# A change to a kernel

A Trainium2 kernel in raw Bass for eight cores. Each change is traced through the code before it is run; then its result is given, and at the end why.

## The inputs

From the reference program:

~~~python
D_MODEL = 1024
BATCH = 4
SEQ = 8192
DEPTH = 1
N_META = 16
GLA_HEADS = 4
GLA_DK = D_MODEL // 2
GLA_DV = D_MODEL
GLA_DKH = GLA_DK // GLA_HEADS
GLA_DVH = GLA_DV // GLA_HEADS
GLA_RANK = 16
GATE_TAU = 16.0
CHUNK = 64
META_PAD = CHUNK - N_META
CONF_CH = D_MODEL
CONF_K = 31
D_FF = 2816
FFN_K = 3
IN_WIDTHS = (GLA_DK, GLA_DK, GLA_DV, GLA_DV, GLA_RANK, 2 * CONF_CH, D_MODEL, D_MODEL)
N_IN = sum(IN_WIDTHS)
RMS_EPS = 1e-6
LN_EPS = 1e-5
def setup_inputs(seed: int = 0) -> dict:
    key = jax.random.key(seed)
    ks = jax.random.split(key, 24)
    nrm = lambda k, shape, s: jax.random.normal(k, shape, jnp.float32) * s
    return {
        "x": nrm(ks[0], (BATCH, SEQ, D_MODEL), 1.0),
        "meta_tokens": nrm(ks[1], (N_META, D_MODEL), 1.0),
        "norm_mix_g": 1.0 + nrm(ks[2], (DEPTH, D_MODEL), 0.02),
        "w_in": nrm(ks[3], (DEPTH, D_MODEL, N_IN), D_MODEL ** -0.5),
        "w_alpha_up": nrm(ks[4], (DEPTH, GLA_RANK, GLA_DK), GLA_RANK ** -0.5),
        "b_alpha": nrm(ks[5], (DEPTH, GLA_DK), 0.1),
        "gla_norm_g": 1.0 + nrm(ks[6], (DEPTH, GLA_DV), 0.02),
        "w_gla_o": nrm(ks[7], (DEPTH, GLA_DV, D_MODEL), GLA_DV ** -0.5),
        "conf_dw_w": nrm(ks[8], (DEPTH, CONF_K, CONF_CH), CONF_K ** -0.5),
        "conf_dw_b": nrm(ks[9], (DEPTH, CONF_CH), 0.02),
        "conf_ln_g": 1.0 + nrm(ks[10], (DEPTH, CONF_CH), 0.02),
        "conf_ln_b": nrm(ks[11], (DEPTH, CONF_CH), 0.02),
        "w_conf_o": nrm(ks[12], (DEPTH, CONF_CH, D_MODEL), CONF_CH ** -0.5),
        "w_out": nrm(ks[13], (DEPTH, D_MODEL, D_MODEL), D_MODEL ** -0.5),
        "norm_ffn_g": 1.0 + nrm(ks[14], (DEPTH, D_MODEL), 0.02),
        "w_up": nrm(ks[15], (DEPTH, D_MODEL, 2 * D_FF), D_MODEL ** -0.5),
        "ffn_dw_w": nrm(ks[16], (DEPTH, FFN_K, D_FF), FFN_K ** -0.5),
        "ffn_dw_b": nrm(ks[17], (DEPTH, D_FF), 0.02),
        "w_down": nrm(ks[18], (DEPTH, D_FF, D_MODEL), D_FF ** -0.5),
        "final_norm_g": 1.0 + nrm(ks[19], (D_MODEL,), 0.02),
    }
~~~

## The kernel

This version passes the check below. Parts that the changes do not touch are left out, as marked.

~~~python
import numpy as np
from contextlib import ExitStack
import concourse.bass as bass
import concourse.mybir as mybir
from concourse.bass_utils import run_bass_kernel_spmd
F32 = mybir.dt.float32
BF16 = mybir.dt.bfloat16
AF = mybir.ActivationFunctionType
ALU = mybir.AluOpType
D = 1024
NB = 3
TTM = NB * 128
DFF = 2816
NFC = DFF // 128
CK = 31
HALO = CK - 1
N_IN = 7184
RMS_EPS = 1e-6
LN_EPS = 1e-5
NSLOT = 5
NPE_TAPS = 29
NPSUM = 8
PB = 4
PT = PB * 128
R_FG, R_G1, R_GG, R_CB, R_LG, R_LB, R_G2, R_CW, R_BA, R_FF = 0, 1, 2, 3, 4, 5, 6, 7, 38, 39
NROW = 64
class Bank:
    def __init__(self, b, n):
        self.b = b
        self.n = n
class Banks:
    def __init__(self):
        self.nxt = 0
        self.held = set()
        self.count = [0] * NPSUM
        self.at = {}
    def take(self, *name, hold=False):
        while self.nxt in self.held:
            self.nxt = (self.nxt + 1) % NPSUM
        b = self.nxt
        self.nxt = (b + 1) % NPSUM
        if hold:
            self.held.add(b)
        u = Bank(b, self.count[b])
        self.count[b] += 1
        self.at[name] = u
        return u
    def free(self, u):
        self.held.discard(u.b)
def build_program(npre_blocks, nfull_blocks):
    nc = bass.Bass("TRN2", target_bir_lowering=False)
    dt = lambda name, shape, dtype, kind: nc.dram_tensor(name, shape, dtype, kind=kind).ap()
# ... lines 53 to 73 left out
    def ws_piece(W, c0, ncols=256):
        return (W[:, c0:c0 + ncols].rearrange("(k p) j -> p k j", p=128), 8, ncols)
    def as_piece(W, k0, nk, c0):
        return (W[k0 * 128:(k0 + nk) * 128, c0:c0 + 512].rearrange("(k p) j -> p k j", p=128), nk, 512)
    def add(name, spec):
        pid[name] = len(pieces)
        pieces.append(spec)
# ... lines 81 to 111 left out
    NP = len(pieces)
    wsc = nc.dram_tensor("wsc", [NP, 128, 2048], BF16, kind="Internal").ap()
# ... lines 114 to 118 left out
    NPT = npre_blocks // PB
    NFULL = nfull_blocks // NB
    v_names = [('v', g, kh) for g in range(2) for kh in range(2)]
    order = [pid[n] for n in v_names] + [pid[n] for _ in range(NFULL) for n in full_names]
    with ExitStack() as stack:
        sb = lambda name, shape, dtype: stack.enter_context(nc.sbuf_tensor(name, shape, dtype))
        sem = lambda name: stack.enter_context(nc.semaphore(name))
# ... lines 126 to 128 left out
        S32 = sb("S32", [128, 4, 256], F32)
        Sbf = sb("Sbf", [128, 4, 256], BF16)
# ... lines 131 to 134 left out
        identf = sb("identf_s", [128, 128], F32)
        maskt = sb("maskt", [128, 128], F32)
        mask4 = sb("mask4", [128, 512], BF16)
        onesb = sb("onesb", [128, 128], BF16)
        wau = sb("wau", [16, 512], BF16)
        rmask = sb("rmask", [128, TTM], F32)
        st_ss = sb("st_ss", [128, 16], F32)
        st_l = sb("st_l", [128, 16], F32)
        st_r = sb("st_r", [128, 16], F32)
        wsl = [sb(f"wsl{i}", [128, 2048], BF16) for i in range(NSLOT)]
        with ExitStack() as pre:
            psbuf = lambda name, shape, dtype: pre.enter_context(nc.sbuf_tensor(name, shape, dtype))
            px = [psbuf(f"px{i}", [128, PB, D], F32) for i in range(2)]
            pxn = [psbuf(f"pxn{i}", [128, PB, D], BF16) for i in range(4)]
            pF = psbuf("pF", [128, 8, PT], BF16)
            pwk = psbuf("pwk", [128, 2, 8, 256], BF16)
            pwa = psbuf("pwa", [128, 8, 16], BF16)
            M32 = psbuf("M32", [128, 4, D], F32)
            pkt = psbuf("pkt", [128, 4, PT], BF16)
# ... lines 154 to 164 left out
        a_e = sb("a_e", [128, 3, TTM], F32)
        a_B = sb("a_B", [128, 2, TTM], F32)
        ebt = sb("ebt", [128, 4, TTM], F32)
        enbt = sb("enbt", [128, 4, TTM], F32)
        vt = sb("vt", [128, NB, D], BF16)
        rs = sb("rs", [128, NB, D], BF16)
        cbuf = sb("cbuf", [128, 8, HALO + TTM], BF16)
        sg1 = sb("sg1", [128, 8, TTM], BF16)
        sg2 = sb("sg2", [128, 8, TTM], BF16)
        Sdec = sb("Sdec", [128, 2, 256], F32)
        kTs = sb("kTs", [128, 2, 512], BF16)
        sTs = sb("sTs", [128, 2, 512], BF16)
        junk = sb("junk", [128, 256], BF16)
        mtmp = sb("mtmp", [128, 2, TTM], F32)
        ybf = sb("ybf", [128, 2, TTM], BF16)
        ysq = sb("ysq", [128, 2, TTM], BF16)
        diagR = sb("diagR", [128, 8 * NPE_TAPS, 128], BF16)
        psb = [stack.enter_context(nc.psum_tensor(f"ps{i}", [128, 512], F32)) for i in range(NPSUM)]
        filled = [sem(f"filled{i}") for i in range(NPSUM)]
# ... lines 184 to 213 left out
        rstd_done = sem("rstd_done")
        xn_done = sem("xn_done")
        og_done = sem("og_done")
        sp_exp = sem("sp_exp")
        sp_ln = sem("sp_ln")
        scan_done = sem("scan_done")
        eb_done = sem("eb_done")
        enb_done = sem("enb_done")
        sig_done = sem("sig_done")
        Sdec_done = sem("Sdec_done")
        S_done = sem("S_done")
        Sbf_done = sem("Sbf_done")
        gss_done = sem("gss_done")
        tap_done = sem("tap_done")
        halo_done = sem("halo_done")
        stats_read = sem("stats_read")
        mu_done = sem("mu_done")
        var_done = sem("var_done")
        lnv_done = sem("lnv_done")
# ... lines 233 to 242 left out
        P = Banks()
        U = P.at
        piece_free = []
        def actT(m):
            if m < 8:
                return sg1[:, m, :]
            if m < 16:
                return sg2[:, m - 8, :]
            if m < 20:
                return qt[:, m - 16, :]
            return kt[:, m - 20, :]
        def y32(c):
            return enbt[:, c, :] if c < 4 else ebt[:, c - 4, :]
        def cv(c, r_):
            return colv[:, c, r_:r_ + 1]
        def ffv(m, v_):
            s_, c = divmod(m, 8)
            return cv(c, R_FF + v_ * 3 + s_)
# ... lines 261 to 271 left out
        CST = 16 * (1 + len(vrows))
        def full(*name):
            u = U[name]
            return filled[u.b], u.n + 1
        def empty(*name):
            u = U[name]
            return drained[u.b], u.n + 1
        def S_new(blk, h):
            return (S_done, 2 * blk + h // 2 + 1) if h % 2 == 0 else empty('dS', blk, h // 2)
        def prefix_over():
            return full('S', 3)
        def tensor_program(pe):
            seq = {'i': 0}
            def piece(name):
                i = seq['i']
                assert order[i] == pid[name], (name, i)
                seq['i'] = i + 1
                _, k, j = pieces[pid[name]]
                pe.wait_ge(piece_in[i % NSLOT], 16 * (i // NSLOT + 1))
                return wsl[i % NSLOT][:, 0:k * j].rearrange("p (k j) -> p k j", k=k)
            def take(*name, hold=False):
                u = P.take(*name, hold=hold)
                if u.n:
                    pe.wait_ge(drained[u.b], u.n)
                return u
            def wait_drained(*name):
                u = U[name]
                pe.wait_ge(drained[u.b], u.n + 1)
            def ws_matmul(u, wp, jc, src, TT):
                for k in range(8):
                    ins = pe.matmul(psb[u.b][:, 0:TT], wp[:, k, jc * 128:(jc + 1) * 128], src[:, k, 0:TT],
                                    start=(k == 0), stop=(k == 7))
                ins.then_inc(filled[u.b], 1)
            def ws_piece_done(u):
                piece_free.append((filled[u.b], u.n + 1))
# ... lines 307 to 331 left out
            def transposes(tag, g, nb, ready):
                pe.wait_ge(*ready)
                for cp in range(4):
                    u = take(tag, g, cp)
                    pst = psb[u.b][:, :].bitcast(BF16)
                    for c in (2 * cp, 2 * cp + 1):
                        for b in range(nb):
                            o_ = (c % 2) * TTM + b * 128
                            ins = pe.transpose(pst[:, o_:o_ + 128], xn[:, b, c * 128:(c + 1) * 128], identb[:, :])
                    ins.then_inc(filled[u.b], 1)
# ... lines 342 to 362 left out
            def v_proj(g, nb):
                for gg in range(2):
                    as_group(('v', g, gg), gg, [('v', gg, 0), ('v', gg, 1)], lambda kc, b: Fm[0][:, kc, :], nb, [4, 4])
            def kT_block(g, b):
                blk = NB * g + b
                u = take('kT', blk)
                pst = psb[u.b][:, :].bitcast(BF16)
                if b == 0:
                    for h in range(4):
                        wait_drained('k', g, h)
                for h in range(4):
                    ins = pe.transpose(pst[:, h * 128:(h + 1) * 128], kt[:, h, b * 128:(b + 1) * 128], identb[:, :])
                ins.then_inc(filled[u.b], 1)
            def state_block(g, b):
                blk = NB * g + b
                for hp in range(2):
                    u = take('dS', blk, hp)
                    if hp == 0:
                        wait_drained('kT', blk)
                        wait_drained('v', g, 0, b)
                        wait_drained('v', g, 1, b)
                    for hh in range(2):
                        h = 2 * hp + hh
                        ins = pe.matmul(psb[u.b][:, hh * 256:(hh + 1) * 256], kTs[:, b % 2, h * 128:(h + 1) * 128],
                                        vt[:, b, h * 256:(h + 1) * 256], start=True, stop=True)
                    ins.then_inc(filled[u.b], 1)
# ... lines 389 to 409 left out
            def p_alr(i):
                u = take('palr', i)
                if i == 0:
                    pe.wait_ge(pw_in, 48)
                for cp in range(4):
                    wait_drained('ptr', i, cp)
                for k in range(8):
                    ins = pe.matmul(psb[u.b][0:16, :], pwa[:, k, :], pF[:, k, :], start=(k == 0), stop=(k == 7))
                ins.then_inc(filled[u.b], 1)
            def p_z(i):
                if i == 0:
                    pe.wait_ge(wau_in, 16)
                wait_drained('palr', i)
                for h in range(4):
                    u = take('pz', i, h)
                    pe.matmul(psb[u.b][:, :], wau[:, h * 128:(h + 1) * 128], palr[:, :],
                              start=True, stop=True).then_inc(filled[u.b], 1)
            def p_k(i):
                for h in range(4):
                    u = take('pk', i, h)
                    for k in range(8):
                        ins = pe.matmul(psb[u.b][:, :], pwk[:, h // 2, k, (h % 2) * 128:(h % 2 + 1) * 128], pF[:, k, :],
                                        start=(k == 0), stop=(k == 7))
                    ins.then_inc(filled[u.b], 1)
            def p_kT(i):
                for h in range(4):
                    wait_drained('pk', i, h)
                for b in range(PB):
                    u = take('pkT', i, b)
                    pst = psb[u.b][:, :].bitcast(BF16)
                    for h in range(4):
                        ins = pe.transpose(pst[:, h * 128:(h + 1) * 128], pkt[:, h, b * 128:(b + 1) * 128], identb[:, :])
                    ins.then_inc(filled[u.b], 1)
            def p_M(i, half):
                if half == 0:
                    for b in range(PB):
                        wait_drained('pkT', i, b)
                for h in (2 * half, 2 * half + 1):
                    for n_ in range(2):
                        u = take('pM', i, h, n_)
                        for b in range(PB):
                            ins = pe.matmul(psb[u.b][:, :], pkT[:, b, h * 128:(h + 1) * 128],
                                            pxn[i % 4][:, b, n_ * 512:(n_ + 1) * 512], start=(b == 0), stop=(b == PB - 1))
                        ins.then_inc(filled[u.b], 1)
# ... lines 454 to 490 left out
            def head_transposes(ti):
                transposes('tru', ti, NB, (xn_done, 2 * NB * ti + NB))
            for ti in range(NFULL):
                g = ti
                TT = TTM
# ... lines 496 to 523 left out
                def gla_scores(b):
                    sl = slice(b * 128, (b + 1) * 128)
                    u = take('sc', g, b)
                    if b == 0:
                        for h in range(4):
                            wait_drained('k', g, h)
                            wait_drained('q', g, h)
                    for h in range(4):
                        ins = pe.matmul(psb[u.b][:, h * 128:(h + 1) * 128], kt[:, h, sl], qt[:, h, sl],
                                        start=True, stop=True)
                    ins.then_inc(filled[u.b], 1)
# ... lines 535 to 555 left out
                def stats_mm(c):
                    wait_drained('cv', g, c)
                    ins = pe.matmul(psb[um.b][:, 0:TT], onesb[:, :], ybf[:, c % 2, 0:TT], start=(c == 0), stop=(c == 7))
                    if c == 7:
                        ins.then_inc(filled[um.b], 1)
                    ins = pe.matmul(psb[uq.b][:, 0:TT], onesb[:, :], ysq[:, c % 2, 0:TT], start=(c == 0), stop=(c == 7))
                    if c == 7:
                        ins.then_inc(filled[uq.b], 1)
                    else:
                        ins.then_inc(stats_read, 1)
                def conv(c):
                    u = take('cv', g, c)
                    wait_drained('c1', g, c)
                    for j in range(NPE_TAPS):
                        ins = pe.matmul(psb[u.b][:, 0:TT], diagR[:, c * NPE_TAPS + j, :], cbuf[:, c, j:j + TT],
                                        start=(j == 0), stop=(j == NPE_TAPS - 1))
                    ins.then_inc(filled[u.b], 1)
                    if c >= 1:
                        stats_mm(c - 1)
# ... lines 575 to 615 left out
                def mg_src(kc, b):
                    if b == 0:
                        pe.wait_ge(mg_done, 8 * ti + kc + 1)
                    return Fm[1][:, kc, :]
# ... lines 620 to 641 left out
                def act_src(kc, b):
                    if b == 0:
                        wait_drained('ub', g, kc)
                    return actT(kc)
# ... lines 646 to 648 left out
        def scalar_program(act):
            n = {'ss': 0, 'ln': 0, 'rstd': 0}
            def rstd_chain(ncols, dim, eps, c0=0):
                act.activation(out=st_l[:, c0:c0 + ncols], in_=st_ss[:, c0:c0 + ncols], func=AF.Ln, scale=1.0 / dim,
                               bias=eps)._wait_ge(ss_done, n['ss']).then_inc(ln_done, 1)
                n['ln'] += 1
                act.activation(out=st_r[:, c0:c0 + ncols], in_=st_l[:, c0:c0 + ncols], func=AF.Exp,
                               scale=-0.5)._wait_ge(ln_done, n['ln']).then_inc(rstd_done, 1)
                n['rstd'] += 1
            def squares(hbuf, junk_of, nb, ready):
                for b in range(nb):
                    row_in = ready(b)
                    act.activation(out=junk_of(b), in_=hbuf[:, b, :], func=AF.Square,
                                   accum_out=st_ss[:, b:b + 1])._wait_ge(*row_in).then_inc(ss_done, 1)
                    n['ss'] += 1
            def scale_rows(hbuf, nb):
                for b in range(nb):
                    act.activation(out=xn[:, b, :], in_=hbuf[:, b, :], func=AF.Copy, scale=st_r[:, b:b + 1])._wait_ge(
                        rstd_done, n['rstd']).then_inc(xn_done, 1)
            def evict_transposes(tag, g, nb, grow, dst):
                n_ = nb * 128
                for cp in (0, 2):
                    u = U[tag, g, cp]
                    pst = psb[u.b][:, :].bitcast(BF16)
                    act.activation(out=dst[:, 2 * cp, 0:n_], in_=pst[:, 0:n_], func=AF.Copy,
                                   scale=cv(2 * cp, grow))._wait_ge(*full(tag, g, cp))
                    act.activation(out=dst[:, 2 * cp + 1, 0:n_], in_=pst[:, TTM:TTM + n_], func=AF.Copy,
                                   scale=cv(2 * cp + 1, grow)).then_inc(drained[u.b], 1)
            def alpha(g, TT, nb, every):
# ... lines 678 to 680 left out
                for h in range(4):
# ... lines 682 to 688 left out
                    if every:
                        act.activation(out=ebt[:, h, 0:TT], in_=a_B[:, h % 2, 0:TT], func=AF.Exp,
                                       scale=-1.0 / 16)._wait_ge(scan_done, 4 * g + h + 1).then_inc(eb_done, 1)
                    else:
                        for b in range(nb):
# ... lines 694 to 696 left out
                            if b == 0:
                                ins._wait_ge(scan_done, 4 * g + h + 1)
                        ins.then_inc(eb_done, 1)
                    act.activation(out=enbt[:, h, 0:TT], in_=a_B[:, h % 2, 0:TT], func=AF.Exp,
                                   scale=1.0 / 16).then_inc(enb_done, 1)
            def kT_evict(g, b):
                blk = NB * g + b
                u = U['kT', blk]
                if blk >= 2:
                    act.wait_ge(*full('dS', blk - 2, 1))
                act.activation(out=kTs[:, b % 2, :], in_=psb[u.b][:, :].bitcast(BF16)[:, 0:512],
                               func=AF.Copy)._wait_ge(*full('kT', blk)).then_inc(drained[u.b], 1)
            act.wait_ge(cst_in, CST)
            act.activation(out=identb[:, :], in_=identf[:, :], func=AF.Copy).then_inc(identb_done, 1)
            act.wait_ge(negb_done, 1)
            def p_squares(i, bs):
                for b in bs:
                    if b == 0:
                        if i >= 4:
                            act.wait_ge(*full('pM', i - 4, 3, 1))
                        act.wait_ge(px_in[i % 2], 16 * (i // 2 + 1))
                    c_ = 4 * (i % 2) + b
                    act.activation(out=pxn[i % 4][:, b, :], in_=px[i % 2][:, b, :], func=AF.Square,
                                   accum_out=st_ss[:, c_:c_ + 1]).then_inc(ss_done, 1)
                    n['ss'] += 1
            def p_rstd(i):
                if i >= 2:
                    act.wait_ge(pxn_done, PB * (i - 1))
                rstd_chain(PB, D, RMS_EPS, 4 * (i % 2))
            def p_softplus(i):
                for h in range(4):
                    u = U['pz', i, h]
                    if i:
                        act.wait_ge(*empty('pk', i - 1, h))
                    act.activation(out=pae[:, h, :], in_=psb[u.b][:, :], func=AF.Exp, scale=-1.0,
                                   bias=negb[:, h:h + 1])._wait_ge(*full('pz', i, h)).then_inc(drained[u.b], 1)
                    act.activation(out=pae[:, h, :], in_=pae[:, h, :], func=AF.Ln,
                                   bias=1.0)._wait_ge(*empty('pz', i, h)).then_inc(psp_ln, 1)
            def p_weights(i):
                for h in range(4):
                    act.activation(out=pae[:, h, :], in_=pcum[:, h, :], func=AF.Exp, scale=1.0 / 16,
                                   bias=pnb[:, i % 2, h:h + 1])._wait_ge(pnb_done, i + 1).then_inc(pw_done, 1)
            def p_evict_transposes(i):
                for cp in (0, 2):
                    u = U['ptr', i, cp]
                    pst = psb[u.b][:, :].bitcast(BF16)
                    act.activation(out=pF[:, 2 * cp, :], in_=pst[:, 0:PT], func=AF.Copy,
                                   scale=cv(2 * cp, R_G1))._wait_ge(*full('ptr', i, cp))
                    act.activation(out=pF[:, 2 * cp + 1, :], in_=pst[:, PT:2 * PT], func=AF.Copy,
                                   scale=cv(2 * cp + 1, R_G1)).then_inc(drained[u.b], 1)
            def p_evict_alr(i):
                u = U['palr', i]
                act.activation(out=palr[:, :], in_=psb[u.b][0:16, :],
                               func=AF.Copy)._wait_ge(*full('palr', i)).then_inc(drained[u.b], 1)
            def p_evict_kT(i):
                for b in range(PB):
                    u = U['pkT', i, b]
                    act.activation(out=pkT[:, b, :], in_=psb[u.b][:, :].bitcast(BF16)[:, 0:512],
                                   func=AF.Copy)._wait_ge(*full('pkT', i, b)).then_inc(drained[u.b], 1)
            def head_norm(ti):
                g = ti
                H = hb[g % 2]
                def ready(b):
                    if b == 0 and ti:
                        act.wait_ge(*full('tru2', g - 1, 3))
                    return x_in[g % 2], 16 * (g // 2 + 1)
                squares(H, lambda b: xn[:, b, :], NB, ready)
                rstd_chain(NB, D, RMS_EPS)
                scale_rows(H, NB)
# ... lines 766 to 785 left out
            for h in range(4):
                u = U['S', h]
                act.activation(out=Sbf[:, h, :], in_=psb[u.b][:, 0:256],
                               func=AF.Copy)._wait_ge(*full('S', h)).then_inc(Sbf0_done, 1)
            for ti in range(NFULL):
                g = ti
                TT = TTM
                H = hb[g % 2]
                alpha(g, TT, NB, True)
                for gg in range(2):
                    for b in range(NB):
                        u = U['v', g, gg, b]
                        act.activation(out=vt[:, b, gg * 512:(gg + 1) * 512], in_=psb[u.b][:, 0:512],
                                       func=AF.Copy)._wait_ge(*full('v', g, gg, b)).then_inc(drained[u.b], 1)
                for gg in range(2):
                    for b in range(NB):
# ... lines 802 to 804 left out
                for c in range(8):
                    u = U['c2', g, c]
                    if c >= 2:
                        act.wait_ge(*empty('c1', g, c - 2))
                    act.activation(out=a_B[:, c % 2, 0:TT], in_=psb[u.b][:, 0:TT],
                                   func=AF.Sigmoid)._wait_ge(*full('c2', g, c)).then_inc(drained[u.b], 1)
                for nm, sg in (('gg', sg1), ('gc', sg2)):
                    for c in range(8):
                        u = U[nm, g, c]
                        act.activation(out=sg[:, c, 0:TT], in_=psb[u.b][:, 0:TT],
                                       func=AF.Sigmoid)._wait_ge(*full(nm, g, c)).then_inc(drained[u.b], 1)
                def gla_norm(b):
                    blk = NB * g + b
                    for h in range(4):
                        if h % 2 == 0:
                            act.wait_ge(*full('o', blk, h // 2))
                        act.activation(out=Sbf[:, h, :], in_=S32[:, h, :],
                                       func=AF.Copy)._wait_ge(*S_new(blk, h)).then_inc(Sbf_done, 1)
                    for h in range(4):
                        u = U['o', blk, h // 2]
                        ins = act.activation(out=junk[:, :], in_=psb[u.b][:, (h % 2) * 256:(h % 2 + 1) * 256],
                                             func=AF.Square, accum_out=st_ss[:, h:h + 1])
                        ins._wait_ge(ss_done, n['ss']).then_inc(ss_done, 1)
                        n['ss'] += 1
                    if b:
                        act.wait_ge(*empty('o', blk - 1, 1))
                    rstd_chain(4, 256, RMS_EPS)
                def conv_evict(c):
                    u = U['cv', g, c]
                    act.activation(out=y32(c)[:, 0:TT], in_=psb[u.b][:, 0:TT], func=AF.Identity,
                                   bias=cv(c, R_CB))._wait_ge(tap_done, (CK - NPE_TAPS) * (8 * ti + c + 1))
                    if c >= 2:
                        act.wait_ge(stats_read, 7 * ti + c - 1)
                    act.activation(out=ybf[:, c % 2, 0:TT], in_=psb[u.b][:, 0:TT], func=AF.Identity, bias=cv(c, R_CB))
                    act.activation(out=ysq[:, c % 2, 0:TT], in_=psb[u.b][:, 0:TT], func=AF.Square,
                                   bias=cv(c, R_CB)).then_inc(drained[u.b], 1)
                kT_evict(g, 0)
                kT_evict(g, 1)
                gla_norm(0)
# ... lines 844 to 854 left out
                act.activation(out=a_e[:, 0, 0:TT], in_=psb[um.b][:, 0:TT],
                               func=AF.Copy)._wait_ge(*full('mean', g)).then_inc(mu_done, 1)
                act.activation(out=a_e[:, 2, 0:TT], in_=a_e[:, 1, 0:TT], func=AF.Ln,
                               bias=LN_EPS)._wait_ge(var_done, ti + 1).then_inc(lnv_done, 1)
                act.activation(out=psb[um.b][:, 0:TT], in_=a_e[:, 2, 0:TT], func=AF.Exp,
                               scale=-0.5)._wait_ge(lnv_done, ti + 1).then_inc(lrstd_done, 1)
                for c in range(8):
                    z_ = (z_done, 7 * ti + c + 1) if c < 7 else empty('msq', g)
                    act.activation(out=Fm[0][:, c, 0:TT], in_=mtmp[:, c % 2, 0:TT], func=AF.Silu, scale=cv(c, R_LG),
                                   bias=cv(c, R_LB))._wait_ge(*z_).then_inc(sc_done, 1)
                def ready2(b):
                    return empty('wo', g, 1, b)
# ... lines 867 to 872 left out
                def ff_tap2(m):
                    if NFC * ti + m >= 3:
                        act.wait_ge(silu_done, NFC * ti + m - 2)
                    act.activation(out=a_e[:, m % 3, 0:TT], in_=psb[U['ua', g, m].b][:, 2:2 + TT], func=AF.Identity,
                                   scale=ffv(m, 2), bias=ffv(m, 3))._wait_ge(*full('ua', g, m)).then_inc(tap2_done, 1)
                def ff_silu(m):
                    if m >= 2:
                        act.wait_ge(*empty('ub', g, m - 2))
                    act.activation(out=a_B[:, m % 2, 0:TT], in_=a_e[:, m % 3, 0:TT],
                                   func=AF.Silu)._wait_ge(*empty('ua', g, m)).then_inc(silu_done, 1)
                ff_tap2(0)
                for m in range(NFC):
# ... lines 885 to 893 left out
        def vector_program(dve):
            n = {'rstd': 0}
            dve.memset(vecs[0:NROW, 0, :], 0.0).then_inc(rows_zero, 1)
            dve.memset(onesb[:, :], 1.0 / D)
            dve.memset(rmask[:, :], 1.0).then_inc(misc_done, 1)
            dve.wait_ge(misc_done, 1)
            for b in range(NB):
                dve.memset(rmask[:, b * 128:b * 128 + 1], 0.0)
            dve.memset(pone[:, :], 1.0)
            dve.memset(pnb[:, :, :], 0.0)
            dve.memset(Fh[:, :, 0:2], 0.0).then_inc(zeros_done, 1)
            for c in range(8):
                u = U['vec', c]
                dve.tensor_copy(colv[:, c, :], psb[u.b][:, 0:NROW])._wait_ge(*full('vec', c)).then_inc(drained[u.b], 1)
                dve.wait_ge(drained[u.b], u.n + 1)
            dve.tensor_scalar(negb[:, :], colv[:, 0:4, R_BA], -1.0, None, ALU.mult).then_inc(negb_done, 1)
            dve.wait_ge(zeros_done, 1)
            def evict_transposes(tag, g, nb, grow, dst):
                n_ = nb * 128
                for cp in (1, 3):
                    u = U[tag, g, cp]
                    pst = psb[u.b][:, :].bitcast(BF16)
                    dve.tensor_scalar(dst[:, 2 * cp, 0:n_], pst[:, 0:n_], cv(2 * cp, grow), None,
                                      ALU.mult)._wait_ge(*full(tag, g, cp))
                    dve.tensor_scalar(dst[:, 2 * cp + 1, 0:n_], pst[:, TTM:TTM + n_], cv(2 * cp + 1, grow), None,
                                      ALU.mult).then_inc(drained[u.b], 1)
            def scans(g, TT):
                for h in range(4):
                    if 4 * g + h >= 2:
                        dve.wait_ge(enb_done, 4 * g + h - 1)
                    dve.tensor_tensor_scan(a_B[:, h % 2, 0:TT], rmask[:, 0:TT], a_e[:, h % 3, 0:TT], 0.0,
                                           ALU.mult, ALU.add)._wait_ge(sp_ln, 4 * g + h + 1).then_inc(scan_done, 1)
            def k_evict(g, TT):
                for h in range(4):
                    u = U['k', g, h]
                    dve.wait_ge(enb_done, 4 * g + h + 1)
                    dve.tensor_tensor(kt[:, h, 0:TT], psb[u.b][:, 0:TT], enbt[:, h, 0:TT],
                                      ALU.mult)._wait_ge(*full('k', g, h)).then_inc(drained[u.b], 1)
            def state_block(g, b):
                blk = NB * g + b
                for hp in range(2):
                    u = U['dS', blk, hp]
                    dve.wait_ge(*full('dS', blk, hp))
                    for hh in range(2):
                        h = 2 * hp + hh
                        el = ebt[:, h, b * 128 + 127:b * 128 + 128]
                        ins = dve.scalar_tensor_tensor(S32[:, h, :], psb[u.b][:, hh * 256:(hh + 1) * 256], el,
                                                       Sdec[:, h % 2, :], ALU.mult, ALU.add)
                        ins._wait_ge(Sdec_done, 4 * blk + h + 1)
                        if hh == 0:
                            ins.then_inc(S_done, 1)
                        else:
                            ins.then_inc(drained[u.b], 1)
            def p_scans(i):
                for h in range(4):
                    if i:
                        dve.wait_ge(pw_done, 4 * (i - 1) + h + 1)
                    dve.tensor_tensor_scan(pcum[:, h, :], pone[:, :], pae[:, h, :], 0.0, ALU.mult,
                                           ALU.add)._wait_ge(psp_ln, 4 * i + h + 1).then_inc(pscan_done, 1)
                if i:
                    dve.wait_ge(pw_done, 4 * i)
                dve.scalar_tensor_tensor(pnb[:, i % 2, :], pcum[:, :, PT - 1], -1.0 / 16, pnb[:, (i + 1) % 2, :],
                                         ALU.mult, ALU.add)._wait_ge(pscan_done, 4 * i + 4).then_inc(pnb_done, 1)
            def p_gather(i, half):
                for h in (2 * half, 2 * half + 1):
                    for n_ in range(2):
                        u = U['pM', i, h, n_]
                        cols = slice(n_ * 512, (n_ + 1) * 512)
                        if i == 0:
                            ins = dve.tensor_copy(M32[:, h, cols], psb[u.b][:, :])
                        else:
                            to = M32 if i < NPT - 1 else Mb
                            ins = dve.tensor_tensor(to[:, h, cols], psb[u.b][:, :], M32[:, h, cols], ALU.add)
                        ins._wait_ge(*full('pM', i, h, n_)).then_inc(drained[u.b], 1)
            def p_decayed_k(i):
                for h in range(4):
                    u = U['pk', i, h]
                    dve.wait_ge(pw_done, 4 * i + h + 1)
                    dve.tensor_tensor(pkt[:, h, :], psb[u.b][:, :], pae[:, h, :],
                                      ALU.mult)._wait_ge(*full('pk', i, h)).then_inc(drained[u.b], 1)
            def p_evict_transposes(i):
                for cp in (1, 3):
                    u = U['ptr', i, cp]
                    pst = psb[u.b][:, :].bitcast(BF16)
                    dve.tensor_scalar(pF[:, 2 * cp, :], pst[:, 0:PT], cv(2 * cp, R_G1), None,
                                      ALU.mult)._wait_ge(*full('ptr', i, cp))
                    dve.tensor_scalar(pF[:, 2 * cp + 1, :], pst[:, PT:2 * PT], cv(2 * cp + 1, R_G1), None,
                                      ALU.mult).then_inc(drained[u.b], 1)
            p_evict_transposes(0)
            for i in range(NPT):
# ... lines 984 to 993 left out
            for h in range(4):
                u = U['S', h]
                dve.wait_ge(Sbf0_done, h + 1)
                dve.tensor_copy(S32[:, h, :], psb[u.b][:, 0:256]).then_inc(drained[u.b], 1)
            dve.wait_ge(mask_in, 32)
            for h in range(4):
                dve.tensor_copy(mask4[:, h * 128:(h + 1) * 128], maskt[:, :]).then_inc(mask4_done, 1)
            dve.memset(cbuf[:, :, 0:HALO], 0.0)
            for ti in range(NFULL):
                g = ti
                TT = TTM
                H = hb[g % 2]
# ... lines 1006 to 1008 left out
                for h in range(4):
                    u = U['q', g, h]
                    dve.wait_ge(eb_done, 4 * g + h + 1)
                    dve.scalar_tensor_tensor(qt[:, h, 0:TT], psb[u.b][:, 0:TT], 128.0 ** -0.5, ebt[:, h, 0:TT],
                                             ALU.mult, ALU.mult)._wait_ge(*full('q', g, h)).then_inc(drained[u.b], 1)
                if ti:
                    dve.wait_ge(halo_done, ti)
                else:
                    for c in range(4, 8):
                        for j in range(NPE_TAPS):
                            dve.tensor_scalar(diagR[:, c * NPE_TAPS + j, :], identb[:, :], cv(c, R_CW + j), None,
                                              ALU.mult).then_inc(diag2_done, 1)
                for c in range(8):
                    u = U['c1', g, c]
                    dve.wait_ge(*empty('c2', g, c))
                    dve.tensor_tensor(cbuf[:, c, HALO:HALO + TT], psb[u.b][:, 0:TT], a_B[:, c % 2, 0:TT],
                                      ALU.mult)._wait_ge(*full('c1', g, c)).then_inc(drained[u.b], 1)
                def masked(b):
                    u = U['sc', g, b]
                    if b >= 2:
                        dve.wait_ge(*full('o', NB * g + b - 2, 1))
                    dve.tensor_tensor(sTs[:, b % 2, :], psb[u.b][:, 0:512], mask4[:, :],
                                      ALU.mult)._wait_ge(*full('sc', g, b)).then_inc(drained[u.b], 1)
                if ti == 0:
                    dve.wait_ge(mask4_done, 4)
                def gla_gate(b):
                    blk = NB * g + b
                    state_block(g, b)
                    dve.wait_ge(*empty('r', g, 1, b))
                    for h in range(4):
                        u = U['o', blk, h // 2]
                        ins = dve.scalar_tensor_tensor(xn[:, b, h * 256:(h + 1) * 256],
                                                       psb[u.b][:, (h % 2) * 256:(h % 2 + 1) * 256], st_r[:, h:h + 1],
                                                       rs[:, b, h * 256:(h + 1) * 256], ALU.mult, ALU.mult)
                        if h == 0:
                            ins._wait_ge(rstd_done, base + b + 1)
                        if h % 2 == 1:
                            ins.then_inc(drained[u.b], 1)
                def conv_taps(c):
                    u = U['cv', g, c]
                    for j in range(NPE_TAPS, CK):
                        prev = (tap_done, (CK - NPE_TAPS) * (8 * ti + c) + j - NPE_TAPS) if j > NPE_TAPS else full('cv', g, c)
                        dve.scalar_tensor_tensor(psb[u.b][:, 0:TT], cbuf[:, c, j:j + TT], cv(c, R_CW + j),
                                                 psb[u.b][:, 0:TT], ALU.mult, ALU.add)._wait_ge(*prev).then_inc(tap_done, 1)
                masked(0)
                masked(1)
                gla_gate(0)
                conv_taps(0)
                masked(2)
                gla_gate(1)
                conv_taps(1)
                gla_gate(2)
                conv_taps(2)
                conv_taps(3)
                evict_transposes('trog', g, NB, R_GG, Fm[1])
                for c in range(4, 8):
                    conv_taps(c)
                um = U['mean', g]
                uq = U['msq', g]
                dve.tensor_tensor(a_e[:, 1, 0:TT], psb[um.b][:, 0:TT], a_e[:, 0, 0:TT],
                                  ALU.mult)._wait_ge(mu_done, ti + 1).then_inc(nmr_done, 1)
                dve.wait_ge(*full('msq', g))
                dve.tensor_tensor(a_e[:, 1, 0:TT], psb[uq.b][:, 0:TT], a_e[:, 1, 0:TT],
                                  ALU.subtract)._wait_ge(nmr_done, 2 * ti + 1).then_inc(var_done, 1)
                dve.scalar_tensor_tensor(psb[uq.b][:, 0:TT], a_e[:, 0, 0:TT], -1.0, psb[um.b][:, 0:TT],
                                         ALU.mult, ALU.mult)._wait_ge(lrstd_done, ti + 1).then_inc(nmr_done, 1)
                dve.wait_ge(nmr_done, 2 * ti + 2)
                for c in range(8):
                    ins = dve.tensor_tensor(mtmp[:, c % 2, 0:TT], y32(c)[:, 0:TT], psb[um.b][:, 0:TT], ALU.mult)
                    if c >= 2:
                        ins._wait_ge(sc_done, 8 * ti + c - 1)
                    ins.then_inc(*((z1_done, 1) if c < 7 else (drained[um.b], 1)))
                    z1_ = (z1_done, 7 * ti + c + 1) if c < 7 else empty('mean', g)
                    ins = dve.tensor_tensor(mtmp[:, c % 2, 0:TT], mtmp[:, c % 2, 0:TT], psb[uq.b][:, 0:TT], ALU.add)
                    ins._wait_ge(*z1_).then_inc(*((z_done, 1) if c < 7 else (drained[uq.b], 1)))
                for m in range(8):
                    u = U['go', g, m]
                    dve.tensor_tensor(sg1[:, m, 0:TT], psb[u.b][:, 0:TT], sg1[:, m, 0:TT],
                                      ALU.mult)._wait_ge(*full('go', g, m)).then_inc(drained[u.b], 1)
                for m in range(8):
                    u = U['co', g, m]
# ... lines 1090 to 1093 left out
                    dve.tensor_tensor(mtmp[:, m % 2, 0:TT], psb[u.b][:, 0:TT], sg2[:, m, 0:TT],
                                      ALU.mult)._wait_ge(*full('co', g, m)).then_inc(drained[u.b], 1)
                for gg in range(2):
                    for b in range(NB):
# ... lines 1098 to 1102 left out
                def ff_taps(m):
                    n_ = NFC * ti + m
                    ua = U['ua', g, m]
                    A_ = a_e[:, m % 3, 0:TT]
                    dve.scalar_tensor_tensor(A_, psb[ua.b][:, 1:1 + TT], ffv(m, 1), A_, ALU.mult,
                                             ALU.add)._wait_ge(tap2_done, n_ + 1).then_inc(ff_done, 1)
                    dve.scalar_tensor_tensor(A_, psb[ua.b][:, 0:TT], ffv(m, 0), A_, ALU.mult,
                                             ALU.add)._wait_ge(ff_done, n_ + 1).then_inc(drained[ua.b], 1)
                def ff_gate(m):
                    ub = U['ub', g, m]
                    dve.wait_ge(*full('ub', g, m))
                    dve.tensor_tensor(actT(m)[:, 0:TT], psb[ub.b][:, 0:TT], a_B[:, m % 2, 0:TT],
                                      ALU.mult)._wait_ge(silu_done, NFC * ti + m + 1).then_inc(drained[ub.b], 1)
                for m in range(NFC):
                    ff_taps(m)
# ... lines 1118 to 1130 left out
                for b in range(NB):
                    dve.scalar_tensor_tensor(H[:, b, :], H[:, b, :], st_r[:, b:b + 1], fgb[:, :], ALU.mult,
                                             ALU.mult)._wait_ge(rstd_done, base + (5 if last else 6)).then_inc(y_ready, 1)
        def gpsimd_program(pool):
            pool.dma_start(out=wau[:, :], in_=w_au[:, :]).then_inc(wau_in, 16)
            def cast(gi):
                for p_i, (src, k, j) in enumerate(pieces):
                    if cast_group[p_i] == gi:
                        pool.dma_start(out=wsc[p_i][:, 0:k * j].rearrange("p (k j) -> p k j", k=k),
                                       in_=src).then_inc(cast_done[gi], 16)
            taps = [(c, j) for c in range(4) for j in range(NPE_TAPS)]
            def diags(lo, hi):
                for c, j in taps[lo:hi]:
                    pool.tensor_scalar(diagR[:, c * NPE_TAPS + j, :], identb[:, :], cv(c, R_CW + j), 0.0, ALU.mult,
                                       ALU.add).then_inc(diag_done, 1)
            def p_scale(i):
                for b in range(PB):
                    c_ = 4 * (i % 2) + b
                    ins = pool.tensor_scalar(pxn[i % 4][:, b, :], px[i % 2][:, b, :], st_r[:, c_:c_ + 1], 0.0, ALU.mult,
                                             ALU.add)
                    if b == 0:
                        ins._wait_ge(rstd_done, i + 1)
                    ins.then_inc(pxn_done, 1)
            def decays(g, b):
                blk = NB * g + b
                for h in range(4):
                    el = ebt[:, h, b * 128 + 127:b * 128 + 128]
                    if b == 0:
                        pool.wait_ge(eb_done, 4 * g + h + 1)
                    if blk:
                        pool.wait_ge(*S_new(blk - 1, h))
                    elif h == 0:
                        pool.wait_ge(*empty('S', 3))
                    ins = pool.tensor_scalar(Sdec[:, h % 2, :], S32[:, h, :], el, 0.0, ALU.mult, ALU.add)
                    if 4 * blk + h >= 2:
                        ins._wait_ge(*S_new(blk if h >= 2 else blk - 1, (h - 2) % 4))
                    ins.then_inc(Sdec_done, 1)
            cast(0)
            pool.wait_ge(identb_done, 1)
            pool.wait_ge(negb_done, 1)
            cast(1)
            p_scale(0)
            cast(2)
            p_scale(1)
            for i in range(NPT):
                if i + 2 < NPT:
                    p_scale(i + 2)
                cast(i + 3)
            pool.wait_ge(*prefix_over())
            rest = ncast - NPT - 3
            per = -(-len(taps) // rest)
            for r_ in range(rest):
                cast(NPT + 3 + r_)
                diags(per * r_, per * r_ + per)
            for ti in range(NFULL):
                g = ti
                TT = TTM
                for b in range(NB):
                    decays(g, b)
                pool.tensor_copy(cbuf[:, :, 0:HALO], cbuf[:, :, TT:TT + HALO])._wait_ge(
                    tap_done, (CK - NPE_TAPS) * 8 * (ti + 1)).then_inc(halo_done, 1)
                for m in range(8):
                    pool.tensor_tensor(Fm[1][:, m, 0:TT], mtmp[:, m % 2, 0:TT], sg1[:, m, 0:TT],
                                       ALU.add)._wait_ge(*empty('co', g, m)).then_inc(mg_done, 1)
                pool.tensor_copy(Fh[:, :, 0:2], Fh[:, :, TT:TT + 2])._wait_ge(
                    *full('ua', g, NFC - 1)).then_inc(u2_tail, 1)
        def sync_program(sp):
            st = {'i': 0}
            def stream(upto):
                while st['i'] < min(upto, len(order)):
                    i = st['i']
                    p = order[i]
                    n_ = pieces[p][1] * pieces[p][2]
                    if i < 4 + NP:
                        sp.wait_ge(cast_done[cast_group[p]], cast_total[cast_group[p]])
                    if i >= NSLOT:
                        s_, v_ = piece_free[i - NSLOT]
                        sp.wait_ge(s_, v_)
                    sp.dma_start(out=wsl[i % NSLOT][:, 0:n_], in_=wsc[p][:, 0:n_]).then_inc(piece_in[i % NSLOT], 16)
                    st['i'] = i + 1
            def load(g):
                if g == 1:
                    u = U['vec', 7]
                    sp.wait_ge(filled[u.b], u.n + 1)
                if g >= 2:
                    sp.wait_ge(y_out[g % 2], 16 * ((g - 2) // 2 + 1))
                sp.dma_start(out=hb[g % 2][:, :, :],
                             in_=xf[g * TTM:(g + 1) * TTM, :].rearrange("(b p) d -> p b d", p=128)).then_inc(x_in[g % 2], 16)
            def p_load(i):
                r_ = (NPT - 1 - i) * PT
                if i >= 2:
                    sp.wait_ge(pxn_done, PB * (i - 1))
                sp.dma_start(out=px[i % 2][:, :, :],
                             in_=xp[r_:r_ + PT, :].rearrange("(b p) d -> p b d", p=128)).then_inc(px_in[i % 2], 16)
# ... lines 1225 to 1255 left out
            def _(e):
                tensor_program(e)
            @block.scalar
            def _(e):
                scalar_program(e)
            @block.vector
            def _(e):
                vector_program(e)
            @block.gpsimd
            def _(e):
                gpsimd_program(e)
            @block.sync
            def _(e):
                sync_program(e)
    return nc
NPRE_BLOCKS = 32
NFULL_BLOCKS = 33
_CACHE = {}
def make_core_inputs(inputs, npre, nfull, cores=None):
    x = np.asarray(inputs["x"], dtype=np.float32)
    B, S, _ = x.shape
# ... lines 1277 to 1302 left out
def kernel(**inputs):
    x = np.asarray(inputs["x"])
    B, S, _ = x.shape
# ... lines 1306 to 1319 left out
~~~

## The check

Each version is built for the chip and then run in the instruction-level simulator with its race detector on. The run must end, and the outputs must be finite and agree with the reference within bounds. A version can fail by a data race, a semaphore race, a deadlock, NaN or inf, wrong values, a read of memory that it has not written, or a refusal by the build. The simulator fills memory that was never written with NaN and refuses most reads of bytes that still belong to an earlier tile. The race detector takes semaphore waits and drains, with what follows from them, as order. Queue order serves between TensorE's matmuls and transposes, except in the row-tile case below; on another engine it does not order a compute instruction's write after an earlier compute instruction's read, whatever the distance. It also counts as data races, when nothing orders them, two engines on one PSUM bank and 32-partition quadrant, reads included; two matmuls from different row tiles of one tiling mode into one bank and quadrant; and two Pool instructions in which different Q7 cores both read or both write the same 16 partitions, the cores being counted from each operand's start partition. A wait on an engine's compute instruction covers its earlier compute instructions. Most reads of SBUF or PSUM bytes last written under another tensor's name are refused, padding included.

## Change 1, to the kernel above

~~~diff
--- before.py
+++ after.py
@@ -141,6 +141,7 @@
         st_ss = sb("st_ss", [128, 16], F32)
         st_l = sb("st_l", [128, 16], F32)
         st_r = sb("st_r", [128, 16], F32)
+        elast = sb("elast", [128, 4], F32)
         wsl = [sb(f"wsl{i}", [128, 2048], BF16) for i in range(NSLOT)]
         with ExitStack() as pre:
             psbuf = lambda name, shape, dtype: pre.enter_context(nc.sbuf_tensor(name, shape, dtype))
@@ -171,7 +172,6 @@
         cbuf = sb("cbuf", [128, 8, HALO + TTM], BF16)
         sg1 = sb("sg1", [128, 8, TTM], BF16)
         sg2 = sb("sg2", [128, 8, TTM], BF16)
-        Sdec = sb("Sdec", [128, 2, 256], F32)
         kTs = sb("kTs", [128, 2, 512], BF16)
         sTs = sb("sTs", [128, 2, 512], BF16)
         junk = sb("junk", [128, 256], BF16)
@@ -220,7 +220,7 @@
         eb_done = sem("eb_done")
         enb_done = sem("enb_done")
         sig_done = sem("sig_done")
-        Sdec_done = sem("Sdec_done")
+        elast_done = sem("elast_done")
         S_done = sem("S_done")
         Sbf_done = sem("Sbf_done")
         gss_done = sem("gss_done")
@@ -818,8 +818,8 @@
                     for h in range(4):
                         if h % 2 == 0:
                             act.wait_ge(*full('o', blk, h // 2))
-                        act.activation(out=Sbf[:, h, :], in_=S32[:, h, :],
-                                       func=AF.Copy)._wait_ge(*S_new(blk, h)).then_inc(Sbf_done, 1)
+                        act.activation(out=Sbf[:, h, :], in_=S32[:, h, :], func=AF.Copy,
+                                       scale=ebt[:, h, b * 128 + 127:b * 128 + 128])._wait_ge(*S_new(blk, h)).then_inc(Sbf_done, 1)
                     for h in range(4):
                         u = U['o', blk, h // 2]
                         ins = act.activation(out=junk[:, :], in_=psb[u.b][:, (h % 2) * 256:(h % 2 + 1) * 256],
@@ -831,6 +831,8 @@
                     rstd_chain(4, 256, RMS_EPS)
                 def conv_evict(c):
                     u = U['cv', g, c]
+                    if c == 4:
+                        act.wait_ge(elast_done, ti + 1)
                     act.activation(out=y32(c)[:, 0:TT], in_=psb[u.b][:, 0:TT], func=AF.Identity,
                                    bias=cv(c, R_CB))._wait_ge(tap_done, (CK - NPE_TAPS) * (8 * ti + c + 1))
                     if c >= 2:
@@ -901,6 +903,7 @@
                 dve.memset(rmask[:, b * 128:b * 128 + 1], 0.0)
             dve.memset(pone[:, :], 1.0)
             dve.memset(pnb[:, :, :], 0.0)
+            dve.memset(elast[:, :], 1.0)
             dve.memset(Fh[:, :, 0:2], 0.0).then_inc(zeros_done, 1)
             for c in range(8):
                 u = U['vec', c]
@@ -933,15 +936,15 @@
                 blk = NB * g + b
                 for hp in range(2):
                     u = U['dS', blk, hp]
-                    dve.wait_ge(*full('dS', blk, hp))
                     for hh in range(2):
                         h = 2 * hp + hh
-                        el = ebt[:, h, b * 128 + 127:b * 128 + 128]
-                        ins = dve.scalar_tensor_tensor(S32[:, h, :], psb[u.b][:, hh * 256:(hh + 1) * 256], el,
-                                                       Sdec[:, h % 2, :], ALU.mult, ALU.add)
-                        ins._wait_ge(Sdec_done, 4 * blk + h + 1)
+                        el = ebt[:, h, b * 128 - 1:b * 128] if b else elast[:, h:h + 1]
+                        if blk:
+                            dve.wait_ge(*S_new(blk - 1, h))
+                        ins = dve.scalar_tensor_tensor(S32[:, h, :], S32[:, h, :], el,
+                                                       psb[u.b][:, hh * 256:(hh + 1) * 256], ALU.mult, ALU.add)
                         if hh == 0:
-                            ins.then_inc(S_done, 1)
+                            ins._wait_ge(*full('dS', blk, hp)).then_inc(S_done, 1)
                         else:
                             ins.then_inc(drained[u.b], 1)
             def p_scans(i):
@@ -1033,6 +1036,8 @@
                     dve.wait_ge(mask4_done, 4)
                 def gla_gate(b):
                     blk = NB * g + b
+                    if b == 0 and ti:
+                        dve.wait_ge(elast_done, ti)
                     state_block(g, b)
                     dve.wait_ge(*empty('r', g, 1, b))
                     for h in range(4):
@@ -1058,6 +1063,7 @@
                 gla_gate(1)
                 conv_taps(1)
                 gla_gate(2)
+                dve.tensor_copy(elast[:, :], ebt[:, :, TT - 1])._wait_ge(*S_new(NB * g, 3)).then_inc(elast_done, 1)
                 conv_taps(2)
                 conv_taps(3)
                 evict_transposes('trog', g, NB, R_GG, Fm[1])
@@ -1151,20 +1157,6 @@
                     if b == 0:
                         ins._wait_ge(rstd_done, i + 1)
                     ins.then_inc(pxn_done, 1)
-            def decays(g, b):
-                blk = NB * g + b
-                for h in range(4):
-                    el = ebt[:, h, b * 128 + 127:b * 128 + 128]
-                    if b == 0:
-                        pool.wait_ge(eb_done, 4 * g + h + 1)
-                    if blk:
-                        pool.wait_ge(*S_new(blk - 1, h))
-                    elif h == 0:
-                        pool.wait_ge(*empty('S', 3))
-                    ins = pool.tensor_scalar(Sdec[:, h % 2, :], S32[:, h, :], el, 0.0, ALU.mult, ALU.add)
-                    if 4 * blk + h >= 2:
-                        ins._wait_ge(*S_new(blk if h >= 2 else blk - 1, (h - 2) % 4))
-                    ins.then_inc(Sdec_done, 1)
             cast(0)
             pool.wait_ge(identb_done, 1)
             pool.wait_ge(negb_done, 1)
@@ -1185,8 +1177,6 @@
             for ti in range(NFULL):
                 g = ti
                 TT = TTM
-                for b in range(NB):
-                    decays(g, b)
                 pool.tensor_copy(cbuf[:, :, 0:HALO], cbuf[:, :, TT:TT + HALO])._wait_ge(
                     tap_done, (CK - NPE_TAPS) * 8 * (ti + 1)).then_inc(halo_done, 1)
                 for m in range(8):
~~~

### Trace

**1. The diff in order.**
- `elast` [128,4] F32 is added and `Sdec` [128,2,256] F32 removed. Semaphore `Sdec_done` becomes `elast_done`.
- ACT `gla_norm`: the copy S32 to Sbf gains `scale=ebt[:, h, b*128+127]`.
- ACT `conv_evict`: at c == 4 it waits for `elast_done` ≥ ti+1.
- DVE setup: `elast` is set to 1.0 before the Fh memset.
- DVE `state_block`: S32 = S32·el + dS, with el from the preceding block's last column, or from `elast` at b = 0.
- DVE `gla_gate`: at b == 0, ti > 0, it waits for `elast_done` ≥ ti. After `gla_gate(2)`, ebt[:, :, TT-1] is copied into `elast`.
- Pool: `decays` and its three calls per tile go, with their waits on `eb_done`, `S_new` and `empty('S', 3)`.

**2. Arithmetic.** Before, S = el·dS + el·S_prev. Now S32 holds T = el_prev·T_prev + dS, and Sbf takes el·T. Block 0: el_prev = 1, so T = S0 + dS and Sbf = el0·(S0 + dS), equal to the former value. Block 1 uses column 127, which is block 0's last; block 2 uses 255; block 3 (tile 1, b = 0) uses `elast`, which is column 383 of tile 0. The initial Sbf comes directly from bank 'S', with no decay owed. The sums agree up to fp32 rounding, and dS is the same matmul. No printed consumer of S32 outside this pair remains.

**3. Operands.** `scalar_tensor_tensor(S32, S32, el, psb, mult, add)` computes (S32·el)+dS, the argument order that `conv_taps` uses. It has one PSUM tensor input and one SBUF tensor input, and the scalar is [128,1] F32. The Trainium skill's page on PSUM allows VectorE one tensor input from PSUM. ACT Copy with a per-partition scale is the form of `scale_rows`. The `elast` copy reads [128,4] with step 384 elements and writes [128,4]. All start at partition 0.

**4. First read of `elast` and S32.** The memset of `elast` precedes the Fh memset that increments `zeros_done`, and DVE runs `dve.wait_ge(zeros_done, 1)`. The pointer scalar is therefore ordered after it. Block 0 has no `S_new` wait, and `empty('S', 3)` left with Pool: could DVE read S32 behind its own unfinished `tensor_copy`? The VectorE page warns that the pipeline drain does not make such a read safe. DVE copies S32 first, then the four mask4 pieces, and before `gla_gate(0)` runs `dve.wait_ge(mask4_done, 4)`. That wait is on later DVE instructions and covers the S32 copies. This closes.

**5. S32 from block to block.** The wait is `S_new(blk-1, h)`. For blk = 1: h = 0 waits S_done ≥ 1, h = 2 waits ≥ 2, and h = 1 and 3 wait on the drained counts of dS banks of block 0. S_done rises at h = 0 and h = 2, so block 32 waits at 63 and 64. The read after write is ordered. ACT still reads S32 of blk while DVE goes on; can block blk+1 overwrite it early? After `state_block(g, b)`, `gla_gate` waits `rstd_done, base + b + 1`, issued by ACT after all four Sbf copies of that block. Every later S32 write follows that wait, tile boundaries included.

**6. dS banks.** The wait on `full('dS', blk, hp)` moved onto the hh = 0 instruction; hh = 1 follows it on an in-order queue, and an executed wait orders what comes after it. The bank is released only by hh = 1, whose `drained` increment covers hh = 0.

**7. Reads of ebt.** DVE waited `eb_done, 4 * g + h + 1` for h = 0..3 in the q eviction, before any `gla_gate`. ACT reads back ebt it wrote itself: its copy waits `S_new(blk, h)`, signalled by DVE after the eb_done waits, so the write is ordered through DVE.

**8. Overwrites of ebt.** `y32(c)` with c ≥ 4 is ebt. At c = 4 ACT waits `elast_done ≥ ti+1`. The elast copy stands after `gla_gate(2)`, whose rstd wait covers ACT's own reads of ebt, and the increment covers DVE's earlier scalar reads. Both kinds of read are thus ordered before the overwrite, the ACT one included, where queue order alone would not count. The next tile's alpha comes later still on ACT.

**9. Reuse of `elast`.** The copy waits `S_new(NB*g, 3)`, the drained count of the h = 3 instruction of the tile's first block, the last reader of `elast`. The next tile's read waits `elast_done ≥ ti`: 1 for tile 1, 10 for tile 10. There is one incrementer and increments are in order, so no wait can be met by a different increment.

**10. Deadlock?** `conv_evict(4)` already waits for taps of c = 4, which DVE issues after the elast copy, so the added wait asks for something already needed. The elast copy depends only on block NB·g, already issued. No new cycle arises.

**11. Waits lost with Pool's `decays`.** `Sdec_done` formerly ordered DVE behind Pool's earlier work: halo copy, mg adds, Fh copy.
- Halo: `dve.wait_ge(halo_done, ti)` stays.
- mg adds reading mtmp and sg1: `mg_src` waits `mg_done` up to 8·ti+8, PE then fills 'wo', and DVE consumes that. The consumption lies in left-out lines, though ACT's `empty('wo', g, 1, b)` shows the bank is drained before the norm.
- Fh copy: `u2_tail` is incremented, but its waits are in left-out lines; whether DVE waits for it before rewriting Fh cannot be decided here.
- diagR from Pool: `diag_done` has waits only in left-out lines, but the readers are PE matmuls, which `Sdec_done` could have ordered only indirectly.

Pool's halo copy now reaches its wait earlier, but it still waits for `tap_done` 16·(ti+1), behind all the taps and the conv matmuls they follow.

**12. Space.** 16 bytes per partition are added before the prefix scope and 2048 removed after it, so kTs through diagR slide down. They may overlay other prefix buffers. Their printed writes follow the prefix: Pool's diags wait `prefix_over()`, and ACT's and DVE's follow the 'S' evictions. Each is written under its own name before reading. The total cannot be formed, and the growth is tiny.

**13. Weighing.** No fault follows from the printed lines. The riskiest new access is the ACT read of ebt before `conv_evict(4)` overwrites it, closed by `act.wait_ge(elast_done, ti + 1)`. The remaining doubt is an ordering on Fh that may have rested on `Sdec_done`; a failure would most likely be a data race. The forecast is a pass.

Verdict before the run: it passes the check (chance of passing: 83 in 100).

### Result

The version passed the check.

## Why change 1 passed

A near version deadlocked:

~~~text
DeadlockException: Deadlock detected!
simulate(): machine quiescent with 19 timeline(s) still parked — deadlock:
  core 0 I-22063: parked on SemWait { wait: SyncWait { sync_type: semaphore, id: 180, ant_name: Some("S_done"), wait_mode: sem_ge_imm, wait_value: Some(5), wait_reg: None }, receive_overhead_ns: 8 }
  core 0 I-2243: parked on SemWait { wait: SyncWait { sync_type: semaphore, id: 109, ant_name: Some("drained1"), wait_mode: sem_ge_imm, wait_value: Some(39), wait_reg: None }, receive_overhead_ns: 12 }
[cut]
~~~

From that version to this one:

~~~diff
--- before.py
+++ after.py
@@ -1063,7 +1063,6 @@
                 gla_gate(1)
                 conv_taps(1)
-                dve.wait_ge(*S_new(NB * g + NB - 1, 3))
                 gla_gate(2)
-                dve.tensor_copy(elast[:, :], ebt[:, :, TT - 1]).then_inc(elast_done, 1)
+                dve.tensor_copy(elast[:, :], ebt[:, :, TT - 1])._wait_ge(*S_new(NB * g, 3)).then_inc(elast_done, 1)
                 conv_taps(2)
                 conv_taps(3)
~~~

The place that could most easily have broken is the wait guarding the `elast` refresh. In the near version DVE ran `dve.wait_ge(*S_new(NB * g + NB - 1, 3))` before `gla_gate(2)`. For g = 0 that names block 2, h = 3, so it waits on the drained count of bank ('dS', 2, 1). The only printed increment for that is the hh = 1 instruction of `state_block(g, 2)`, which `gla_gate(2)` issues later on the same queue: DVE waits for itself.

The message fits. `S_done` ≥ 5 is 2·2 + 0 + 1, the Sbf copy of block 2, h = 0, left without its increment. The wait `drained1` ≥ 39 may be the DVE self-wait or a TensorE wait held up behind it, since `take` and `wait_drained` wait on the same counts; the message names no engine.

The passing line waits `S_new(NB * g, 3)`, block 0 at g = 0, already signalled by `gla_gate(0)`. That is also the right target: the first block of a tile is the only reader of `elast`. The copy stands after `gla_gate(2)`, so `elast_done` covers DVE's reads of ebt before ACT's `conv_evict(4)` overwrites it.

The rule comes from the code: an in-order queue cannot wait for a count that only its own later instruction supplies.

On a chip. No chip run of this version is shown, and a pass in the simulator leaves that open.

The trace in hindsight. Step 10 decided it, with step 9 for the target of the wait. One phrase in step 10 is false: "depends only on block NB·g, already issued". The copy's own wait is on that block, but it also queues behind `gla_gate(2)`, which waits for `rstd_done, base + b + 1`, as step 8 uses. The no-cycle finding stands, since the taps of c = 4 queue behind the same gate. The simulator pass settles step 11's open doubt over Fh and `u2_tail`, and step 12's space, for the simulator. Step 5 rested on `base`, whose definition is left out; steps 10 and 11 rested partly on left-out lines.

To carry over. When a decay or carry moves onto an in-order engine, check that each wait there names an increment issued earlier on that queue or elsewhere, and that it covers the last reader of the carried value.
